# A change to a kernel

A Trainium2 kernel in raw Bass. Each change is traced through the code before it is run; then its result is given, and at the end why.

## The inputs

From the reference program:

~~~python
D_MODEL = 1024
BATCH = 1
SEQ = 1024
DEPTH = 1
D_MIX = D_MODEL
D_CONV = D_MIX // 2
CONV_GROUPS = 8
D_GLA = D_MIX - D_CONV
GLA_HEADS = 4
HEAD_V = D_GLA // GLA_HEADS
HEAD_K = HEAD_V // 2
D_GLA_K = GLA_HEADS * HEAD_K
GATE_RANK = 16
GATE_NORMALIZER = 16.0
CHUNK = 64
D_FF = 2816
CONV_WIDTH = 3
EPS = 1e-6
SPLIT_SIZES = (D_CONV, D_CONV, D_CONV,
               D_GLA_K, D_GLA_K, D_GLA, D_GLA,
               GATE_RANK, GATE_RANK)
D_IN = sum(SPLIT_SIZES)
N_MIXERS = 2
RMS_EPS = 1e-6
MLA_HEADS = 8
QK_NOPE_DIM = 128
QK_ROPE_DIM = 64
V_HEAD_DIM = 128
Q_LORA_RANK = 384
KV_LORA_RANK = 256
ROPE_THETA = 10000.0
Q_BLOCK = 128
MLA_WIDTH = MLA_HEADS * V_HEAD_DIM
MLA_QK_DIM = QK_NOPE_DIM + QK_ROPE_DIM
MLA_IN_WIDTH = Q_LORA_RANK + KV_LORA_RANK + QK_ROPE_DIM + MLA_WIDTH
HYENA_WIDTH = D_MODEL
HYENA_ORDER = 2
SHORT_CONV = 3
POS_EMB_DIM = 33
POS_BANDS = (POS_EMB_DIM - 1) // 2
FILTER_HIDDEN = 64
N_DIRS = 2
DECAY_TARGET = 1e-2
FAST_DECAY_PCT = 0.3
def setup_inputs(seed=0):
    out = dict(first_inputs(seed))
    for name, value in second_inputs(seed + 1).items():
        if name != "x":
            out[name + "_2"] = value
    return out
def setup_inputs(seed=0):
    import zlib
    import numpy as np
    out = dict(_drawn_inputs(seed))
    spreads = {}
    factors = {'gate_bias_fwd': 4.613,
     'gate_bias_bwd': 4.299,
     'l0_norm_2': 8.0,
     'l0_q_norm_2': 8.0,
     'l0_kv_norm_2': 8.0,
     'final_norm_2': 5.9}
    for name, (base, spread) in spreads.items():
        noise = np.random.default_rng([zlib.crc32(name.encode()), seed]).standard_normal(out[name].shape)
        drawn = base * np.exp(spread * noise) if base else spread * noise
        out[name] = jnp.asarray(drawn.astype(out[name].dtype))
    for name, factor in factors.items():
        out[name] = (out[name] * factor).astype(out[name].dtype)
    return out
~~~

## The kernel

This version passes the check below. Parts that the changes do not touch are left out, as marked.

~~~python
from contextlib import ExitStack
import concourse.bass as bass
from concourse import mybir
ACT = mybir.ActivationFunctionType
ALU = mybir.AluOpType
AX = mybir.AxisListType
F32 = mybir.dt.float32
F32R = mybir.dt.float32r
U8 = mybir.dt.uint8
P = 128
T = 1024
HT = 512
D = 1024
KT = D // P
# ... lines 15 to 28 left out
RING = 3
STG = 2
U_CONV = 13
U_OUT = 25
U_FF = 33
U_LOOP = U_FF + 4
U_L0 = 99
# ... lines 36 to 38 left out
C_PRE, C_POST, C_FPRE, C_FPOST, C_L0, C_FIN = (KT * n for n in range(6))
# ... lines 40 to 46 left out
def block_kernel(nc, xT, w_units, cols, w_gate, cos_t, sin_t, ident_t, mask_t, outT):
    ctx = ExitStack()
    with ctx:
        def sem(name):
            return ctx.enter_context(nc.semaphore(name))
# ... lines 52 to 63 left out
        ones = sb("ones", [P, P])
# ... lines 65 to 69 left out
        rstd = sb("rstd", [P, T])
        root = sb("root", [P, T])
        sq = sb("sq", [P, 2, T])
# ... lines 73 to 80 left out
        yo, = over(("yo", [P, KT, T], F32))
# ... lines 82 to 101 left out
        ah, al, cc, uu = over(("ah", [P, 4, T], F32R), ("al", [P, 4, T], F32R), ("cc", [P, 2, T], F32),
# ... lines 103 to 110 left out
        psum = ctx.enter_context(nc.psum_tensor("psum", [P, 8, HT], F32))
        def bank(n):
            return psum[:, n, :]
        def slot(n):
            return psum[:, 2 * n:2 * n + 2, :].rearrange("p a b -> p (a b)")
# ... lines 116 to 121 left out
        def chunk_kv(c):
            q = c // 2
            return bank(4 + 2 * (c % 2) + q // 4)[:, q % 4 * P:q % 4 * P + P]
        w_loaded = [sem(f"w_loaded{i}") for i in range(STG)]
        w_high, w_split = sem("w_high"), sem("w_split")
        unit_done = sem("unit_done")
        col_in, const_in, x_in = sem("col_in"), sem("const_in"), [sem(f"x_in{k}") for k in range(KT)]
        ones_set, m01_set, pad_set = sem("ones_set"), sem("m01_set"), sem("pad_set")
        mask_set = sem("mask_set")
        h_hi, h_lo, sq_ready, sq_used = sem("h_hi"), sem("h_lo"), sem("sq_ready"), sem("sq_used")
        root_ready, rstd_ready, evac = sem("root_ready"), sem("rstd_ready"), sem("evac")
        go_silu, spilled = sem("go_silu"), [sem(f"spilled{j}") for j in range(3)]
        gate_done, gate_fn, la_ready, cum_ready = sem("gate_done"), sem("gate_fn"), sem("la_ready"), sem("cum_ready")
        prod_ready, conv_mid, conv_sum = sem("prod_ready"), sem("conv_mid"), sem("conv_sum")
        ya_hi, ya_lo = sem("ya_hi"), sem("ya_lo")
        q_in, k_in, v_in, g_in = sem("q_in"), sem("k_in"), sem("v_in"), sem("g_in")
        exp_qk, to_last, exp_last, prep_done = sem("exp_qk"), sem("to_last"), sem("exp_last"), sem("prep_done")
        kout_ready = sem("kout_ready")
        kt_done, vt_done, kot_ready, vv_ready = sem("kt_done"), sem("vt_done"), sem("kot_ready"), sem("vv_ready")
# ... lines 141 to 147 stand in the diff
        down_done, down_evac = sem("down_done"), sem("down_evac")
        rope_in, rope_part, kp_sum, kp_hi, kp_lo = sem("rope_in"), sem("rope_part"), sem("kp_sum"), sem("kp_hi"), sem("kp_lo")
        csq_ready, cacc_step, csum_done, c_root, c_rstd = sem("csq_ready"), sem("cacc_step"), sem("csum_done"), sem("c_root"), sem("c_rstd")
        c_norm, c_hi, c_lo = sem("c_norm"), sem("c_hi"), sem("c_lo")
        gate_silu, gate_out = sem("gate_silu"), [sem(f"gate_out{j}") for j in range(3)]
        piece_done, piece_hi, piece_out = sem("piece_done"), sem("piece_hi"), sem("piece_out")
        qp_part, qp_sum, qp_hi, qp_lo = sem("qp_part"), sem("qp_sum"), sem("qp_hi"), sem("qp_lo")
        s_done, s_max, s_bias, s_exp = sem("s_done"), sem("s_max"), sem("s_bias"), sem("s_exp")
        s_inv, p_ready, t_done, pt_hi, pt_lo = sem("s_inv"), sem("p_ready"), sem("t_done"), sem("pt_hi"), sem("pt_lo")
        pv_done, og_ready = sem("pv_done"), sem("og_ready")
        gate_in, head_out = [sem(f"gate_in{g}") for g in range(2)], [sem(f"head_out{g}") for g in range(2)]
        o_in, oh_ready, ol_ready = [sem("o_in0"), sem("o_in1")], sem("oh_ready"), sem("ol_ready")
        res_in, half_done, y_scaled = [sem(f"res_in{m}") for m in range(KT)], sem("half_done"), sem("y_scaled")
        fin_half, out_half = sem("fin_half"), sem("out_half")
        fsq_ready, facc_step, fin_ready, out_done = sem("fsq_ready"), sem("facc_step"), sem("fin_ready"), sem("out_done")
# ... lines 163 to 166 left out
        PIECES = (
# ... lines 168 to 170 left out
        AHEAD = ("K0", "K1", "N0", "R0")
        PAIR = len(PIECES[0]) + len(PIECES[1])
        def pieces(pair, par, step, place, last):
            base, found = pair * PAIR + (len(AHEAD) + len(PIECES[0]) * par), []
# ... lines 175 to 183 left out
        def _(sync):
            def load(u, s, reuse):
                if reuse is not None:
                    sync.wait_ge(w_split, reuse)
# ... lines 188 to 196 left out
            for k in range(KT):
                sync.wait_ge(fin_half, k + 1)
                sync.dma_start(outT[k, :, 0:HT], y3[:, k, 0:HT]).then_inc(out_half, DMA)
            sync.wait_ge(out_half, KT * DMA)
        @block.gpsimd
        def _(pool):
            pool.memset(ones[:, :], 1.0)
# ... lines 204 to 211 left out
            def split(u, s, slot_, loaded, used):
                pool.wait_ge(w_loaded[s], loaded)
                if used is not None:
                    pool.wait_ge(unit_done, used)
                pool.tensor_tensor(wh[:, slot_], wstage[:, s], ones[:, :].unsqueeze(1).to_broadcast([P, 8, P]),
                                   ALU.mult).then_inc(w_high, 1)
                pool.wait_ge(w_high, u + 1)
                pool.tensor_tensor(wl[:, slot_], wstage[:, s], wh[:, slot_].bitcast(F32),
                                   ALU.subtract).then_inc(w_split, 1)
            for u in range(6):
                split(u, u % STG, u % RING, DMA * (u // STG + 1), u - RING + 1 if u >= RING else None)
            main = NU // 6
            with pool.Fori(1, main) as i:
                for j in range(6):
                    split(i * 6 + j, j % STG, j % RING, i * (3 * DMA) + DMA * (j // STG + 1),
# ... lines 227 to 233 stand in the diff
        @block.tensor
        def _(pe):
            SPLIT = ((wh, 0), (wh, 1), (wl, 0))
            def products(out, wslot, b, x, xk, start, stop):
                for n, (w, part) in enumerate(SPLIT):
                    for half in range(2):
                        t = slice(half * HT, half * HT + HT)
                        mm = pe.matmul(out[:, t], w[:, wslot, b, :], x[part][:, xk, t],
                                       start=start and n == 0, stop=stop and n == 2)
                return mm
            def unit(out, wslot, x):
                for k in range(KT):
                    mm = products(out, wslot, k, x, k, k == 0, k == KT - 1)
                mm.then_inc(unit_done, 1)
            def first_units(wslots, n):
                for k in range(KT):
                    pe.wait_ge(h_lo, n * KT + k + 1)
                    for j, wslot in enumerate(wslots):
                        mm = products(slot(j), wslot, k, (hh, hl), k, k == 0, k == KT - 1)
                        if k == KT - 1:
                            mm.then_inc(unit_done, 1)
                    pe.wait_ge(sq_ready, n * KT + k + 1)
                    sums(slot(3), sq[:, k % 2, :], k == 0, k == KT - 1).then_inc(sq_used, 1)
            def sums(out, x, start=True, stop=True):
                for half in range(2):
# ... lines 259 to 264 stand in the diff
            first_units((0,), 0)
            def spilled_units(i):
                for j in range(3):
                    pe.wait_ge(w_split, i * 3 + (j + 2))
                    if isinstance(i, int):
                        if j == 2:
                            pe.wait_ge(evac, 1)
                    else:
                        pe.wait_ge(evac, i * 3 + (j - 1))
                    unit(slot((1 + j) % 3), (1 + j) % 3, H)
# ... lines 275 to 278 left out
            for g in range(HEADS):
                pe.wait_ge(evac, 11 + g)
                for half in range(2):
                    t = slice(half * HT, half * HT + HT)
                    mm = pe.matmul(slot((13 + g) % 3)[:, t], wg[:, g, :], lr[:, t], start=True, stop=True)
                mm.then_inc(gate_done, 1)
            with pe.Fori(0, 4) as j:
                for r in range(3):
                    pe.wait_ge(w_split, j * 3 + (U_CONV + r + 1))
                    pe.wait_ge(evac, j * 3 + (15 + r))
                    unit(slot((17 + r) % 3), (U_CONV + r) % RING, H)
            def gla_scores(h):
# ... lines 291 to 294 left out
                else:
                    pe.wait_ge(evac, 29)
# ... lines 297 to 323 left out
            def gla_output(h):
# ... lines 325 to 329 left out
                for n in range(TT):
# ... lines 331 to 333 left out
                    for c in (2 * n, 2 * n + 1):
                        tok = slice(c * CH, (c + 1) * CH)
# ... lines 336 to 339 left out
                sums(slot(0), sq[:, 0, :]).then_inc(osum_done, 1)
# ... lines 341 to 345 left out
            Y = [((yah, yal), k) for k in range(4)] + [((ybh, ybl), k) for k in range(4)]
            def out_unit(m, wslot, pslot):
                pe.wait_ge(w_split, m + (U_OUT + 1))
                if not isinstance(m, int):
                    pe.wait_ge(evac, m + 27)
                for k, (x, xk) in enumerate(Y):
                    if isinstance(m, int) and m == 0:
                        if k == 0:
                            pe.wait_ge(ya_lo, 4)
                        if k >= 4:
                            pe.wait_ge(yb_lo, k - 3)
# ... lines 357 to 376 stand in the diff
                for m in range(KT):
                    if not isinstance(groups, int) or groups or m >= 2:
                        pe.wait_ge(down_evac, groups * KT + (m - 1))
                    for kk in range(2):
                        mm = products(slot(2 + m % 2), (wslot + kk) % RING, m, (ah, al), 2 * buf + kk,
                                      kk == 0, kk == 1)
                    if m < KT - 1:
                        mm.then_inc(down_done, 1)
                    else:
                        mm.then_inc(unit_done, 2)
            def ff_group(i, d, first):
# ... lines 388 to 409 stand in the diff
                if j >= 3:
                    pe.wait_ge(evac, 37 + j - 2)
                unit(slot(j % 3), j % RING, H)
            def gate_unit(m, r):
# ... lines 414 to 420 stand in the diff
                pe.wait_ge(cacc_step, (QT, CT)[n])
                if n:
                    pe.wait_ge(c_root, 1)
                sums(slot(3), acc[:, :]).then_inc(csum_done, 1)
# ... lines 425 to 427 left out
            pe.wait_ge(evac, 51)
            pe.wait_ge(c_lo, CT)
            pe.wait_ge(kp_lo, 1)
            def project(out, wslot, b0, tiles, half):
                t = slice(half * HT, half * HT + HT)
                for n, k in enumerate(tiles):
                    for m, (w, x) in enumerate(((wh, ch), (wh, cl), (wl, ch))):
# ... lines 435 to 437 left out
            def piece(number, kind, bk, out_before, pair, par):
                ahead = kind in AHEAD
                u = U_ATT + (1 if kind[0] == "V" else (2, 3)[par] if ahead else 2 * par)
                pe.wait_ge(w_split, pair * 3 + (u + 1))
# ... lines 442 to 515 left out
            def last_products(m, k, halves=(0, 1)):
                for n in range(3):
                    w, part = SPLIT[n]
# ... lines 519 to 523 left out
            def first_heads(m, ks):
                pe.wait_ge(w_split, U_LAST + m + 1)
# ... lines 526 to 528 left out
                if ks[-1] == KT - 1:
                    mm.then_inc(unit_done, 1)
# ... lines 531 to 544 left out
            for m in range(2, KT - 1):
                pe.wait_ge(w_split, U_LAST + m + 1)
                if m >= 3:
                    pe.wait_ge(evac, 51 + m - 2)
                for k in range(KT):
                    mm = last_products(m, k)
# ... lines 551 to 567 stand in the diff
            for k in range(KT):
                act.dma_start(xin[:, k, :], xT[k]).then_inc(x_in[k], DMA)
            act.dma_start(wg[:, :, :], w_gate).then_inc(const_in, DMA)
            act.dma_start(idn[:, :], ident_t).then_inc(const_in, DMA)
            act.dma_start(rstd[:, 0:2 * P], mask_t).then_inc(const_in, DMA)
            def high_and_square(src, gain, n, k):
                act.activation(hh[:, k, :], src, ACT.Copy, scale=col[:, gain + k:gain + k + 1]).then_inc(h_hi, 1)
                if n * KT + k >= 2:
                    act.wait_ge(sq_used, n * KT + k - 1)
# ... lines 577 to 582 stand in the diff
                high_and_square(xin[:, k, :], C_PRE, 0, k)
            act.wait_ge(sq_used, KT)
            act.wait_ge(ones_set, 1)
            take_root(root[:, :], slot(3), D, None, root_ready)
            def spills(i):
                for j in range(3):
                    act.wait_ge(evac, i * 3 + (j + 2))
# ... lines 590 to 595 left out
            act.wait_ge(rstd_ready, 1)
            for g in range(HEADS):
                z = sq[:, g % 2, :]
                act.wait_ge(evac, 14 + g)
                if g:
                    act.wait_ge(la_ready, g)
                act.activation(root[:, :], z, ACT.Abs).then_inc(gate_fn, 1)
                act.wait_ge(gate_fn, 3 * g + 1)
                act.activation(root[:, :], root[:, :], ACT.Exp, scale=-1.0).then_inc(gate_fn, 1)
                act.wait_ge(gate_fn, 3 * g + 2)
                act.activation(root[:, :], root[:, :], ACT.Ln, bias=1.0).then_inc(gate_fn, 1)
# ... lines 607 to 621 left out
            with act.Fori(0, 4) as j:
# ... lines 623 to 626 left out
                act.activation(yah[:, j, :], conv[:, :], ACT.Copy).then_inc(ya_hi, 1)
# ... lines 628 to 634 left out
            def decay_q(h):
                e1, e2 = ((qk0, qk1)[h % 2][:, n, :] for n in range(2))
                if h < 2:
                    act.wait_ge(unit_done, U_OUT)
                act.activation(e1, cum[:, h, :], ACT.Exp, scale=1 / 16)
                act.activation(e2, cum[:, h, :], ACT.Exp, scale=-1 / 16).then_inc(exp_qk, 1)
            def turned_kv(h):
# ... lines 642 to 644 left out
                act.activation(kot[:, :], slot(1), ACT.Copy).then_inc(kot_ready, 1)
# ... lines 646 to 649 left out
                act.activation(vv[:, h % 2, :], slot(1), ACT.Copy).then_inc(vv_ready, 1)
# ... lines 651 to 657 left out
            for h in range(HEADS):
# ... lines 659 to 665 left out
                act.activation(ty[:, :], slot(0), ACT.Copy)
                act.activation(sq[:, 0, :], slot(0), ACT.Square).then_inc(osq_ready, 1)
# ... lines 668 to 670 left out
                take_root(root[:, :], slot(0), P, None, oroot)
                act.wait_ge(o_norm, 3 * h + 3)
                act.activation(ybh[:, h, :], ty[:, :], ACT.Copy).then_inc(yb_hi, 1)
# ... lines 674 to 676 left out
                act.dma_start(xr[:, k, :], xT[k]).then_inc(xr_in[k], DMA)
            def out_tile(m, b):
                act.wait_ge(unit_done, m + (U_OUT + 1))
                act.activation(yo[:, m, :], slot((b + 1) % 3), ACT.Copy)
                if not isinstance(m, int) or m >= 2:
# ... lines 682 to 691 stand in the diff
                    act.dma_start(dest[k], yo[:, k, :]).then_inc(res_out, DMA)
                    if k + 2 < KT:
                        act.dma_start(xr[:, k % 2, :], source[k + 2]).then_inc(xr_in[k % 2], DMA)
                    high_and_square(yo[:, k, :], gain, n, k)
                act.wait_ge(sq_used, (n + 1) * KT)
                take_root(root[:, :], slot(3), D, None, root_ready)
            residual(1, C_FPRE, xT, resid1)
            def ff_pair(p, b):
                act.wait_ge(tap_sum, p * 6 + 3)
                act.activation(cc[:, 0, :], cc[:, 0, :], ACT.Silu).then_inc(act_silu, 1)
                act.wait_ge(a_mul, p + 1)
                act.activation(ah[:, b, :], cc[:, 1, :], ACT.Copy).then_inc(a_hi, 1)
            ff_pair(0, 0)
            ff_pair(1, 1)
            def ff_group(i, d, first):
                for j in range(2):
                    if not first:
                        act.wait_ge(unit_done, i * 12 + (U_LOOP + 6 * d - 6 + 0))
                    ff_pair(i * 4 + (2 * (1 + d) + j), 2 * ((1 + d) % 2) + j)
            ff_group(0, 0, True)
            ff_group(0, 1, False)
            with act.Fori(1, 5) as i:
                ff_group(i, 0, False)
                ff_group(i, 1, False)
# ... lines 716 to 728 stand in the diff
            act.wait_ge(kp_sum, 1)
            act.activation(kph[:, :], root[:, :], ACT.Copy).then_inc(kp_hi, 1)
            for n in range(CT):
                act.wait_ge(evac, 39 + n)
                if n >= 2:
                    act.wait_ge(cacc_step, n - 1)
                act.activation(sq[:, n % 2, :], cq[:, n, :], ACT.Square).then_inc(csq_ready, 1)
            def gate_tile(m, r):
                act.wait_ge(evac, m + 44)
# ... lines 738 to 740 left out
            for n in range(2):
# ... lines 742 to 745 left out
                take_root(root[:, :], slot(3), (QR, KVR)[n], None, c_root)
                for k in (range(QT), range(QT, CT))[n]:
# ... lines 748 to 750 left out
                    act.activation(ch[:, k, :], cq[:, k, :], ACT.Copy).then_inc(c_hi, 1)
# ... lines 752 to 755 left out
            def piece(number, kind, bk, out_before, pair, par):
                if kind[0] == "R":
                    g = int(kind[1])
                    act.wait_ge(qp_sum, pair * 4 + (2 * par + g + (3 if kind in AHEAD else 1)))
                    act.activation(qhi[:, :], rope[:, 0, :], ACT.Copy).then_inc(qp_hi, 1)
# ... lines 761 to 769 left out
                act.activation(out, bank(bk), ACT.Copy).then_inc(piece_hi, 1)
# ... lines 771 to 853 left out
            for g in range(2):
                t = slice(g * HT, g * HT + HT)
                act.wait_ge(og_ready, 2 * MH - 1 + g)
                act.activation(head_parts(7)[0][:, t], root[:, t], ACT.Copy).then_inc(oh_ready, 1)
# ... lines 858 to 860 left out
            for m in range(KT - 1):
                act.wait_ge(evac, 52 + m)
                if m >= 2:
                    act.wait_ge(facc_step, m - 1)
                act.activation(sq[:, m % 2, :], y3[:, m, :], ACT.Square).then_inc(fsq_ready, 1)
                act.activation(y3[:, m, :], y3[:, m, :], ACT.Copy,
                               scale=col[:, C_FIN + m:C_FIN + m + 1]).then_inc(y_scaled, 1)
            for half in range(2):
                t = slice(half * HT, half * HT + HT)
                act.wait_ge(evac, 51 + KT + half)
                act.wait_ge(facc_step, KT - 2)
# ... lines 872 to 879 stand in the diff
            act.wait_ge(out_done, KT * DMA)
        @block.vector
        def _(dve):
            f32 = lambda ap: ap.bitcast(F32)
            def inverse(n):
# ... lines 885 to 890 stand in the diff
                                         ALU.mult, ALU.subtract).then_inc(h_lo, 1)
            def scaled(out, src, signal):
                dve.tensor_tensor(out, src, rstd[0:out.shape[0], :], ALU.mult).then_inc(signal, 1)
            for k in range(KT):
                low_of(xin[:, k, :], C_PRE, 0, k)
            dve.wait_ge(const_in, 3 * DMA)
            for n in range(4):
                dve.tensor_copy(mask[:, :, n * P:(n + 1) * P],
                                rstd[:, 0:2 * P].rearrange("p (a b) -> p a b", a=2)).then_inc(mask_set, 1)
            dve.wait_ge(mask_set, 4)
            inverse(1)
            dve.wait_ge(unit_done, 1)
            scaled(lr[:, :], slot(0)[0:32, :], evac)
            dve.memset(prod[:, 0:1], 0.0)
            dve.memset(prod[:, T + 1:T + 2], 0.0).then_inc(pad_set, 1)
            def spills(i):
                for j in range(3):
                    dve.wait_ge(unit_done, i * 3 + (j + 2))
                    if not isinstance(i, int):
                        dve.wait_ge(spilled[j], i * DMA)
                    scaled(spill[:, j, :], slot((1 + j) % 3), evac)
# ... lines 912 to 915 left out
            for g in range(HEADS):
                z = sq[:, g % 2, :]
                dve.wait_ge(gate_done, g + 1)
                dve.tensor_scalar(z, slot((13 + g) % 3), col[:, C_BIAS + g:C_BIAS + g + 1], None,
                                  ALU.add).then_inc(evac, 1)
                dve.wait_ge(gate_fn, 3 * g + 3)
                dve.scalar_tensor_tensor(z, z, 0.0, root[:, :], ALU.min, ALU.subtract).then_inc(la_ready, 1)
                dve.wait_ge(la_ready, g + 1)
                dve.tensor_tensor_scan(cum[0:CH, g, :], m01[0:CH, :], z[0:CH, :], 0.0, ALU.mult,
                                       ALU.add).then_inc(cum_ready, 1)
                dve.tensor_tensor_scan(cum[CH:P, g, ::-1], m01[CH:P, ::-1], z[CH:P, ::-1], 0.0, ALU.mult,
                                       ALU.add).then_inc(cum_ready, 1)
            dve.wait_ge(pad_set, 1)
            with dve.Fori(0, 4) as j:
                tap = lambda n: col[:, bass.ds(j * 3 + (C_CA + n), 1)]
                dve.wait_ge(unit_done, j * 3 + (U_CONV + 1))
                scaled(gc[:, :], slot(2), evac)
                dve.wait_ge(unit_done, j * 3 + (U_CONV + 2))
                scaled(prod[:, 1:T + 1], slot(0), evac)
                dve.wait_ge(evac, j * 3 + 19)
# ... lines 936 to 976 left out
            def masked(h, s):
# ... lines 978 to 982 left out
                dve.copy_predicated(scb[:, :], mask[:, 1, :], bank(3)).then_inc(sc_masked, 1)
                dve.wait_ge(sc_masked, 2 * h + s + 1)
                dve.tensor_tensor(sc[:, s * HT:(s + 1) * HT], scf[:, :], scb[:, :], ALU.add).then_inc(sc_ready, 1)
            def states(h):
# ... lines 987 to 990 left out
                for n in range(NCH - 1):
                    for way, rows, c, to in ((0, slice(0, CH), n, n + 1),
# ... lines 993 to 995 left out
                        dve.scalar_tensor_tensor(spv[rows, to, :], spv[rows, c, :],
                                                 dec[rows, h % 2, c:c + 1], chunk_kv(c)[rows, :], ALU.mult,
                                                 ALU.add).then_inc(state_step, 1)
            def head_norm(h):
                dve.wait_ge(oroot, h + 1)
                dve.reciprocal(rstd[:, :], root[:, :]).then_inc(o_norm, 1)
                dve.wait_ge(o_norm, 3 * h + 1)
                dve.tensor_tensor(ty[:, :], ty[:, :], rstd[:, :], ALU.mult).then_inc(o_norm, 1)
# ... lines 1004 to 1023 left out
                    prepare_q(h + 2)
                head_norm(h)
            def add_squares(out, src, m, signal, count):
                if m == 0:
                    dve.tensor_copy(out, src).then_inc(signal, 1)
# ... lines 1029 to 1037 stand in the diff
                        c = (n - 1) * KT + k
                        dve.scalar_tensor_tensor(yo[:, k, :], yo[:, k, :], col[:, post + k:post + k + 1],
                                                 rstd[:, :], ALU.mult, ALU.mult).then_inc(res_scaled, 1)
                        dve.wait_ge(res_scaled, c + 1)
                        dve.wait_ge(xr_in[k % 2], DMA * (4 * (n - 1) + k // 2 + 1))
                        dve.tensor_tensor(yo[:, k, :], yo[:, k, :], xr[:, k % 2, :],
# ... lines 1044 to 1063 stand in the diff
                        dve.wait_ge(tap_sum, p * 6 + (3 * s + n // 2 + 1))
                        dve.scalar_tensor_tensor(cc[:, s, :], uu[:, s, n:n + T], tap(s, n), cc[:, s, :], ALU.mult,
                                                 ALU.add).then_inc(tap_sum, 1)
                between(0)
                dve.wait_ge(tap_sum, p * 6 + 6)
                dve.wait_ge(act_silu, p + 1)
                dve.tensor_tensor(cc[:, 1, :], cc[:, 1, :], cc[:, 0, :], ALU.mult).then_inc(a_mul, 1)
                between(1)
                dve.wait_ge(a_hi, p + 1)
# ... lines 1073 to 1079 stand in the diff
                else:
                    dve.wait_ge(unit_done, base + 2)
                dve.tensor_tensor(yo[:, m, :], yo[:, m, :], slot(2 + m % 2), ALU.add).then_inc(down_evac, 1)
            def ff_group(i, d):
                base = i * 12 + (U_LOOP + 6 * d)
                for j in range(2):
                    ff_pair(i * 4 + (2 * (1 + d) + j), 2 * ((1 + d) % 2) + j, base + 2 * j,
                            (lambda m: down(base + 4, i * 2 + d, m)) if j else nothing)
                for m in range(2, KT):
                    down(base + 4, i * 2 + d, m)
# ... lines 1090 to 1106 stand in the diff
                dve.tensor_tensor(tmp[64:P, :], src[0:64, :], sinv[0:64, :], ALU.mult).then_inc(parts, 1)
                dve.wait_ge(parts, count)
                dve.tensor_tensor(out, out, tmp, ALU.add).then_inc(signal, 1)
            dve.wait_ge(rope_in, 2 * DMA)
            dve.wait_ge(unit_done, U_L0 + 1)
            scaled(acc[:, :], slot(0), evac)
            dve.wait_ge(evac, 38)
            rotate(acc[:, :], cost[:, :], sint[:, :], root[:, :], sq[:, 0, :], rope_part, 1, kp_sum, qp_part)
            dve.wait_ge(kp_hi, 1)
            dve.tensor_tensor(kpl[:, :], root[:, :], f32(kph[:, :]), ALU.subtract).then_inc(kp_lo, 1)
            dve.wait_ge(kp_lo, 1)
            for n in range(CT):
                dve.wait_ge(unit_done, U_L0 + n + 2)
                scaled(cq[:, n, :], slot((1 + n) % 3), evac)
                dve.wait_ge(csq_ready, n + 1)
                if n in (0, QT):
                    if n:
                        dve.wait_ge(csum_done, 1)
                    dve.tensor_copy(acc[:, :], sq[:, n % 2, :]).then_inc(cacc_step, 1)
                else:
                    dve.wait_ge(cacc_step, n)
                    dve.tensor_tensor(acc[:, :], acc[:, :], sq[:, n % 2, :], ALU.add).then_inc(cacc_step, 1)
            def gate_tile(m):
                dve.wait_ge(unit_done, U_L0 + 7 + m)
# ... lines 1131 to 1134 left out
            for n in range(2):
                gate_tile(n)
                dve.wait_ge(c_root, n + 1)
                dve.reciprocal(root[:, :], root[:, :]).then_inc(c_rstd, 1)
                dve.wait_ge(c_rstd, n + 1)
                for k in (range(QT), range(QT, CT))[n]:
                    dve.scalar_tensor_tensor(cq[:, k, :], cq[:, k, :], col[:, C_CN + k:C_CN + k + 1],
                                             root[:, :], ALU.mult, ALU.mult).then_inc(c_norm, 1)
# ... lines 1143 to 1146 left out
            def low(dst, src, high_, count, wait, signal):
                dve.wait_ge(wait, count)
                dve.tensor_tensor(dst, src, f32(high_), ALU.subtract).then_inc(signal, 1)
            def piece(number, kind, bk, out_before, pair, par):
# ... lines 1151 to 1162 left out
                if kind[0] == "K":
                    part = slice(half * HT, half * HT + HT)
# ... lines 1165 to 1183 left out
            def inverse_sum(pair, par, n):
                c = pair * 16 + (8 * par + n)
                dve.wait_ge(s_exp, c + 1)
                dve.reciprocal(stat[:, n % 4, 3:4], stat[:, n % 4, 2:3]).then_inc(s_inv, 1)
# ... lines 1188 to 1191 left out
            def gated(pair, par, g):
# ... lines 1193 to 1196 left out
                dve.tensor_tensor(root[:, t], bank(6), rstd[:, t], ALU.mult).then_inc(og_ready, 1)
            def head_pair(pair, first, last):
                for par in range(2):
                    before = (pair, 0) if par else (pair - 1, 1)
                    for n in range(8):
# ... lines 1202 to 1210 left out
                        elif not (first and par == 0):
# ... lines 1212 to 1217 left out
            def head_low(k):
                low(head_parts(k)[1], sq[:, k % 2, :], head_parts(k)[0], k + 1, oh_ready, ol_ready)
            for number, kind in enumerate(AHEAD):
# ... lines 1221 to 1229 left out
            for g in range(2):
                if g:
                    gated(3, 1, 1)
                t = slice(g * HT, g * HT + HT)
                low(head_parts(7)[1][:, t], root[:, t], head_parts(7)[0][:, t], MH + g, oh_ready, ol_ready)
            for m in range(KT - 1):
# ... lines 1236 to 1242 stand in the diff
                t = slice(half * HT, half * HT + HT)
# ... lines 1244 to 1255 stand in the diff
def _units(np, inputs):
    def up(w, cols):
        return w[:, cols].reshape(KT, P, P).transpose(1, 0, 2)
    def blocks(parts):
# ... lines 1260 to 1263 left out
    ranks = np.zeros((D, P), w.dtype)
# ... lines 1265 to 1348 left out
~~~

## The check

Each version is built for the chip and then run in the instruction-level simulator with its race detector on. The run must end, and the outputs must be finite and agree with the reference within bounds. A version can fail by a data race, a semaphore race, a deadlock, NaN or inf, wrong values, a read of memory that it has not written, or a refusal by the build. The simulator fills memory that was never written with NaN and refuses most reads of bytes that still belong to an earlier tile.

## Change 1, to the kernel above

~~~diff
--- before.py
+++ after.py
@@ -141,7 +141,8 @@
         kv_done, state_step, sc_done, sc_masked = sem("kv_done"), sem("state_step"), sem("sc_done"), sem("sc_masked")
         sc_ready, o_done, osq_ready, osum_done = sem("sc_ready"), sem("o_done"), sem("osq_ready"), sem("osum_done")
         oroot, o_norm, yb_hi, yb_lo = sem("oroot"), sem("o_norm"), sem("yb_hi"), sem("yb_lo")
-        acc_step, sum_done = sem("acc_step"), sem("sum_done")
+        acc_step, half_sum, half_root, half_rstd = sem("acc_step"), sem("half_sum"), sem("half_root"), sem("half_rstd")
+        half_tile = sem("half_tile")
         xr_in, res_scaled, res_ready, res_out = [sem("xr_in0"), sem("xr_in1")], sem("res_scaled"), sem("res_ready"), sem("res_out")
         yo_zero, up_evac, tap_sum = sem("yo_zero"), sem("up_evac"), sem("tap_sum")
         act_silu, a_mul, a_hi, a_lo = sem("act_silu"), sem("a_mul"), sem("a_hi"), sem("a_lo")
@@ -227,7 +228,7 @@
                           i * 6 + (j - RING + 1))
             for u in range(6 * main, NU):
                 split(u, u % STG, u % RING, DMA * (u // STG + 1), u - RING + 1)
-            pool.wait_ge(rstd_ready, 6)
+            pool.wait_ge(half_rstd, 5)
             for k in range(KT):
                 pool.wait_ge(y_scaled, k + 1)
                 pool.tensor_tensor(y3[:, k, 0:HT], y3[:, k, 0:HT], rstd[:, 0:HT], ALU.mult).then_inc(fin_half, 1)
@@ -259,6 +260,9 @@
                     t = slice(half * HT, half * HT + HT)
                     mm = pe.matmul(out[:, t], ones[:, :], x[:, t], start=start, stop=stop)
                 return mm
+            def sum_half(half, n):
+                pe.matmul(bank(n), ones[:, :], root[:, half * HT:half * HT + HT], start=True,
+                          stop=True).then_inc(half_sum, 1)
             H = (hh, hl)
             pe.wait_ge(ones_set, 1)
             pe.wait_ge(w_split, 1)
@@ -357,20 +361,32 @@
                     mm = products(slot(pslot), wslot, k, x, xk, k == 0, k == KT - 1)
                 mm.then_inc(unit_done, 1)
             out_unit(0, U_OUT % RING, 1)
-            out_unit(1, (U_OUT + 1) % RING, 2)
             with pe.Fori(0, 2) as i:
                 for r in range(3):
-                    out_unit(i * 3 + (2 + r), (U_OUT + 2 + r) % RING, r)
-            pe.wait_ge(acc_step, 8)
-            sums(slot(3), root[:, :]).then_inc(sum_done, 1)
+                    out_unit(i * 3 + (1 + r), (U_OUT + 1 + r) % RING, (2 + r) % 3)
+            pe.wait_ge(w_split, U_FF)
+            pe.wait_ge(evac, 27 + KT - 1)
+            for half in range(2):
+                t = slice(half * HT, half * HT + HT)
+                for k, (x, xk) in enumerate(Y):
+                    if half and k == KT // 2:
+                        pe.wait_ge(acc_step, KT)
+                        sum_half(0, 6)
+                    for n, (w, part) in enumerate(SPLIT):
+                        mm = pe.matmul(bank(4 + half), w[:, (U_FF - 1) % RING, k, :], x[part][:, xk, t],
+                                       start=k == 0 and n == 0, stop=k == KT - 1 and n == 2)
+                mm.then_inc(unit_done if half else half_done, 1)
+            pe.wait_ge(acc_step, KT + 1)
+            sum_half(1, 7)
             pe.wait_ge(w_split, U_FF + 2)
             pe.wait_ge(evac, 37)
-            pe.wait_ge(root_ready, 2)
+            pe.wait_ge(half_root, 2)
             first_units((U_FF % RING, (U_FF + 1) % RING), 1)
             for j in range(2, 4):
                 pe.wait_ge(w_split, U_FF + j + 1)
-                pe.wait_ge(up_evac, j - 1)
-                unit(slot(j % 2), (U_FF + j) % RING, H)
+                if j == 3:
+                    pe.wait_ge(root_ready, 2)
+                unit(slot(j), (U_FF + j) % RING, H)
             def down(base, buf, groups, wslot=(U_LOOP + 4) % RING):
                 pe.wait_ge(w_split, base + 2)
                 pe.wait_ge(a_lo, groups * 2 + 2)
@@ -388,22 +404,39 @@
                 base = i * 12 + (U_LOOP + 6 * d)
                 for j in range(4):
                     pe.wait_ge(w_split, base + (j + 1))
-                    pe.wait_ge(up_evac, i * 8 + (4 * (1 + d) + j - 1))
+                    pe.wait_ge(up_evac, j + 1 if first and j < 2 else i * 8 + (4 * (1 + d) + j - 1))
                     unit(slot(j % 2), (U_LOOP + j) % RING, H)
-                if first:
-                    pe.wait_ge(root_ready, 3)
                 down(base + 4, d % 2, i * 2 + d)
             ff_group(0, 0, True)
             ff_group(0, 1, False)
             with pe.Fori(1, 5) as i:
                 ff_group(i, 0, False)
                 ff_group(i, 1, False)
-            down(U_LOOP + 60, 0, 10, (U_LOOP + 60) % RING)
-            pe.wait_ge(acc_step, 16)
-            sums(slot(3), root[:, :]).then_inc(sum_done, 1)
+            pe.wait_ge(w_split, U_L0)
+            pe.wait_ge(a_lo, 22)
+            for half in range(2):
+                t = slice(half * HT, half * HT + HT)
+                for m in range(KT):
+                    if half and m == 3:
+                        pe.wait_ge(up_evac, 44)
+                        pe.wait_ge(acc_step, 2 * KT + 1)
+                        sum_half(0, 0)
+                    c = half * KT + m
+                    pe.wait_ge(down_evac, 10 * KT + (-1 if c < 2 else max(0, c - 3)))
+                    for kk in range(2):
+                        for n, (w, part) in enumerate(SPLIT):
+                            mm = pe.matmul(bank(4 + m % 4), w[:, (U_LOOP + 60 + kk) % RING, m, :],
+                                           (ah, al)[part][:, kk, t], start=kk == 0 and n == 0,
+                                           stop=kk == 1 and n == 2)
+                    if c < 2 * KT - 1:
+                        mm.then_inc(down_done, 1)
+                    else:
+                        mm.then_inc(unit_done, 2)
+            pe.wait_ge(acc_step, 3 * KT + 1)
+            sum_half(1, 1)
             pe.wait_ge(w_split, U_L0 + 2)
             pe.wait_ge(up_evac, 44)
-            pe.wait_ge(root_ready, 4)
+            pe.wait_ge(half_root, 4)
             first_units((0, 1), 2)
             for j in range(2, 6):
                 pe.wait_ge(w_split, U_L0 + j + 1)
@@ -414,7 +447,7 @@
                 pe.wait_ge(w_split, m + (U_L0 + 7))
                 pe.wait_ge(evac, m + 41)
                 unit(slot(r), r, H)
-            pe.wait_ge(root_ready, 5)
+            pe.wait_ge(root_ready, 3)
             for m in range(2):
                 gate_unit(m, m)
             for n in range(2):
@@ -551,17 +584,15 @@
                 mm.then_inc(unit_done, 1)
             pe.wait_ge(w_split, NU)
             pe.wait_ge(evac, 51 + KT - 3)
-            def last_sum(half):
-                t = slice(half * HT, half * HT + HT)
-                pe.wait_ge(facc_step, KT + half)
-                pe.matmul(slot(3)[:, t], ones[:, :], root[:, t], start=True, stop=True).then_inc(sum_done, 1)
             for half in range(2):
                 for k in range(KT):
-                    if half and k == KT - 2:
-                        last_sum(0)
+                    if half and k == KT // 2:
+                        pe.wait_ge(facc_step, KT)
+                        sum_half(0, 6)
                     mm = last_products(KT - 1, k, (half,))
                 mm.then_inc(half_done, 1)
-            last_sum(1)
+            pe.wait_ge(facc_step, KT + 1)
+            sum_half(1, 7)
         @block.scalar
         def _(act):
             act.dma_start(col[:, :], cols).then_inc(col_in, DMA)
@@ -577,6 +608,9 @@
                 act.activation(sq[:, k % 2, :], src, ACT.Square).then_inc(sq_ready, 1)
             def take_root(out, src, count, done, signal):
                 act.activation(out, src, ACT.Sqrt, bias=epsc[:, :], scale=1.0 / count).then_inc(signal, 1)
+            def half_roots(half, n, count):
+                act.wait_ge(half_sum, count)
+                take_root(root[:, half * HT:half * HT + HT], bank(n), D, None, half_root)
             act.wait_ge(col_in, DMA)
             for k in range(KT):
                 act.wait_ge(x_in[k], DMA)
@@ -682,10 +716,16 @@
                     act.wait_ge(acc_step, m - 1)
                 act.activation(sq[:, b % 2, :], slot((b + 1) % 3), ACT.Square).then_inc(evac, 1)
             act.wait_ge(yb_lo, HEADS)
-            for m in range(KT):
+            for m in range(KT - 1):
                 out_tile(m, m)
-            act.wait_ge(sum_done, 1)
-            take_root(root[:, :], slot(3), D, None, root_ready)
+            for half in range(2):
+                t = slice(half * HT, half * HT + HT)
+                act.wait_ge(*((unit_done, U_FF) if half else (half_done, 1)))
+                act.activation(yo[:, KT - 1, t], bank(4 + half), ACT.Copy)
+                if half == 0:
+                    act.wait_ge(acc_step, KT - 2)
+                act.activation(sq[:, 1, t], bank(4 + half), ACT.Square).then_inc(evac if half else half_tile, 1)
+                half_roots(half, 6 + half, half + 1)
             def residual(n, gain, source, dest):
                 for k in range(KT):
                     act.wait_ge(res_ready, (n - 1) * KT + k + 1)
@@ -716,13 +756,17 @@
             act.wait_ge(res_out, KT * DMA)
             for k in range(2):
                 act.dma_start(xr[:, k, :], resid1[k]).then_inc(xr_in[k], DMA)
-            for m in range(KT):
-                act.wait_ge(down_evac, 10 * KT + m + 1)
-                if m >= 2:
-                    act.wait_ge(acc_step, KT + m - 1)
-                act.activation(sq[:, m % 2, :], yo[:, m, :], ACT.Square).then_inc(fsq_ready, 1)
-            act.wait_ge(sum_done, 2)
-            take_root(root[:, :], slot(3), D, None, root_ready)
+            for half in range(2):
+                t = slice(half * HT, half * HT + HT)
+                for m in range(KT):
+                    c = half * KT + m
+                    if c == KT + 4:
+                        half_roots(0, 0, 3)
+                    act.wait_ge(down_evac, 10 * KT + c + 1)
+                    if m >= 2:
+                        act.wait_ge(acc_step, KT + c)
+                    act.activation(sq[:, m % 2, t], yo[:, m, t], ACT.Square).then_inc(fsq_ready, 1)
+            half_roots(1, 1, 4)
             act.dma_start(cost[:, :], cos_t).then_inc(rope_in, DMA)
             act.dma_start(sint[:, :], sin_t).then_inc(rope_in, DMA)
             residual(2, C_L0, resid1, resid2)
@@ -872,8 +916,7 @@
                 act.activation(sq[:, (KT - 1) % 2, t], y3[:, KT - 1, t], ACT.Square).then_inc(fsq_ready, 1)
                 act.activation(y3[:, KT - 1, t], y3[:, KT - 1, t], ACT.Copy,
                                scale=col[:, C_FIN + KT - 1:C_FIN + KT]).then_inc(y_scaled, 1)
-                act.wait_ge(sum_done, 3 + half)
-                take_root(root[:, t], slot(3)[:, t], D, None, root_ready)
+                half_roots(half, 6 + half, 5 + half)
             for k in range(KT):
                 act.wait_ge(fin_ready, k + 1)
                 act.dma_start(outT[k, :, HT:T], y3[:, k, HT:T]).then_inc(out_done, DMA)
@@ -885,6 +928,10 @@
                 dve.wait_ge(root_ready, n)
                 dve.reciprocal(rstd[:, :], root[:, :]).then_inc(rstd_ready, 1)
                 dve.wait_ge(rstd_ready, n)
+            def half_inverse(half, count):
+                dve.wait_ge(half_root, count)
+                t = slice(half * HT, half * HT + HT)
+                dve.reciprocal(rstd[:, t], root[:, t]).then_inc(half_rstd, 1)
             def low_of(src, gain, n, k):
                 dve.wait_ge(h_hi, n * KT + k + 1)
                 dve.scalar_tensor_tensor(hl[:, k, :], src, col[:, gain + k:gain + k + 1], f32(hh[:, k, :]),
@@ -1029,9 +1076,15 @@
                 else:
                     dve.wait_ge(signal, count)
                     dve.tensor_tensor(out, out, src, ALU.add).then_inc(signal, 1)
-            for m in range(KT):
+            for m in range(KT - 1):
                 dve.wait_ge(evac, 30 + m)
                 add_squares(root[:, :], sq[:, m % 2, :], m, acc_step, m)
+            dve.wait_ge(acc_step, KT - 1)
+            for half in range(2):
+                t = slice(half * HT, half * HT + HT)
+                dve.wait_ge(*((evac, 37) if half else (half_tile, 1)))
+                dve.tensor_tensor(root[:, t], root[:, t], sq[:, 1, t], ALU.add).then_inc(acc_step, 1)
+                half_inverse(half, 1 + half)
             def residual(n, post, gain):
                 for k in range(KT + 1):
                     if k < KT:
@@ -1044,20 +1097,20 @@
                                           ALU.add).then_inc(res_ready, 1)
                     if k:
                         low_of(yo[:, k - 1, :], gain, n, k - 1)
+            dve.wait_ge(half_rstd, 2)
+            residual(1, C_POST, C_FPRE)
             inverse(2)
-            residual(1, C_POST, C_FPRE)
-            inverse(3)
             dve.memset(uu[:, :, 0:1], 0.0)
             dve.memset(uu[:, :, T + 1:T + 2], 0.0).then_inc(pad_set, 1)
             dve.wait_ge(pad_set, 3)
             dve.wait_ge(res_out, KT * DMA)
             dve.memset(yo[:, :, :], 0.0).then_inc(yo_zero, 1)
             dve.wait_ge(yo_zero, 1)
-            def ff_pair(p, b, base, between):
+            def ff_pair(p, b, base, between, first=0):
                 tap = lambda s, n: col[:, bass.ds(p * 6 + (C_CF + 3 * s + n), 1)]
                 for s in range(2):
                     dve.wait_ge(unit_done, base + (s + 1))
-                    scaled(uu[:, s, 1:T + 1], slot(s), up_evac)
+                    scaled(uu[:, s, 1:T + 1], slot(first + s), up_evac)
                     dve.wait_ge(up_evac, p * 2 + (s + 1))
                     dve.tensor_scalar(cc[:, s, :], uu[:, s, 1:T + 1], tap(s, 1), None, ALU.mult).then_inc(tap_sum, 1)
                     for n in (0, 2):
@@ -1073,7 +1126,7 @@
                 dve.tensor_tensor(al[:, b, :], cc[:, 1, :], f32(ah[:, b, :]), ALU.subtract).then_inc(a_lo, 1)
             nothing = lambda m: None
             ff_pair(0, 0, U_FF, nothing)
-            ff_pair(1, 1, U_FF + 2, nothing)
+            ff_pair(1, 1, U_FF + 2, nothing, 2)
             def down(base, groups, m):
                 if m < KT - 1:
                     dve.wait_ge(down_done, groups * 7 + (m + 1))
@@ -1090,17 +1143,32 @@
             with dve.Fori(0, 5) as i:
                 ff_group(i, 0)
                 ff_group(i, 1)
-            for m in range(KT):
-                down(U_LOOP + 60, 10, m)
-            for m in range(KT):
-                dve.wait_ge(fsq_ready, m + 1)
+            def last_squares(c):
+                half, m = c // KT, c % KT
+                t = slice(half * HT, half * HT + HT)
+                dve.wait_ge(fsq_ready, c + 1)
                 if m:
-                    add_squares(root[:, :], sq[:, m % 2, :], m, acc_step, KT + m)
+                    dve.wait_ge(acc_step, KT + 1 + c)
+                    dve.tensor_tensor(root[:, t], root[:, t], sq[:, m % 2, t], ALU.add).then_inc(acc_step, 1)
                 else:
-                    dve.tensor_copy(root[:, :], sq[:, 0, :]).then_inc(acc_step, 1)
-            inverse(4)
+                    dve.tensor_copy(root[:, t], sq[:, 0, t]).then_inc(acc_step, 1)
+            for c in range(2 * KT):
+                half, m = c // KT, c % KT
+                t = slice(half * HT, half * HT + HT)
+                if c < 2 * KT - 1:
+                    dve.wait_ge(down_done, 70 + c + 1)
+                else:
+                    dve.wait_ge(unit_done, U_L0)
+                dve.tensor_tensor(yo[:, m, t], yo[:, m, t], bank(4 + m % 4), ALU.add).then_inc(down_evac, 1)
+                if c:
+                    last_squares(c - 1)
+                if c == KT + 5:
+                    half_inverse(0, 3)
+            last_squares(2 * KT - 1)
+            half_inverse(1, 4)
+            dve.wait_ge(half_rstd, 4)
             residual(2, C_FPOST, C_L0)
-            inverse(5)
+            inverse(3)
             def rotate(src, cosv, sinv, out, tmp, parts, count, signal, mid):
                 dve.tensor_tensor(out, src, cosv, ALU.mult).then_inc(mid, 1)
                 dve.tensor_tensor(tmp[0:64, :], src[64:P, :], sinv[64:P, :], ALU.mult)
@@ -1236,7 +1304,7 @@
                 dve.wait_ge(unit_done, U_LAST + m + 1)
                 dve.wait_ge(res_in[m], DMA)
                 dve.tensor_tensor(y3[:, m, :], slot(m % 3), res[:, m, :], ALU.add).then_inc(evac, 1)
-                dve.wait_ge(fsq_ready, KT + m + 1)
+                dve.wait_ge(fsq_ready, 2 * KT + m + 1)
                 add_squares(root[:, :], sq[:, m % 2, :], m, facc_step, m)
             dve.wait_ge(res_in[KT - 1], DMA)
             for half in range(2):
@@ -1244,12 +1312,11 @@
                 dve.wait_ge(half_done, half + 1)
                 dve.tensor_tensor(y3[:, KT - 1, t], slot((KT - 1) % 3)[:, t], res[:, KT - 1, t],
                                   ALU.add).then_inc(evac, 1)
-                dve.wait_ge(fsq_ready, 2 * KT + half)
+                dve.wait_ge(fsq_ready, 3 * KT + half)
                 dve.wait_ge(facc_step, KT - 1)
                 dve.tensor_tensor(root[:, t], root[:, t], sq[:, (KT - 1) % 2, t], ALU.add).then_inc(facc_step, 1)
-                dve.wait_ge(root_ready, 6 + half)
-                dve.reciprocal(rstd[:, t], root[:, t]).then_inc(rstd_ready, 1)
-            dve.wait_ge(rstd_ready, 7)
+                half_inverse(half, 5 + half)
+            dve.wait_ge(half_rstd, 6)
             for k in range(KT):
                 dve.wait_ge(y_scaled, k + 1 if k < KT - 1 else KT + 1)
                 dve.tensor_tensor(y3[:, k, HT:T], y3[:, k, HT:T], rstd[:, HT:T], ALU.mult).then_inc(fin_ready, 1)
~~~

### Trace

1. Hunks in order.
   - Semaphores: `sum_done` goes; `half_sum`, `half_root`, `half_rstd`, `half_tile` arrive. `half_done` stays as declared.
   - Pool waits `half_rstd` 5.
   - PE gets `sum_half(half, n)`: a 512-column sum of `root` into bank n.
   - Output projection: units 1..6 in the loop, unit 7 split into banks 4 and 5, sums in banks 6 and 7, and a new increment of `half_done`.
   - FF start: units 2 and 3 go to slots 2 and 3; `up_evac` waits change.
   - Last down group: 16 half tiles in banks 4 to 7, sums in banks 0 and 1.
   - `root_ready` is renumbered 1..3; the final norm uses `sum_half` into banks 6 and 7.
   - ACT and DVE get matching half loops; `fsq_ready` offsets grow by 8.

2. Output units. `out_unit(i * 3 + (1 + r), ..., (2 + r) % 3)` gives m=1 slot 2, m=2 slot 0, m=3 slot 1, m=6 slot 1, which is (m+1)%3, as in `out_tile`. The wait is `evac, m + 27`: m=3 waits 30, the evacuation of tile 0 in slot 1; m=6 waits 33, that of tile 3. m=1 now waits 28, which is below the 29 that `gla_scores` already waited for. Tile 7 uses banks 4 and 5 (slot 2), last held by tile 4, and waits 34, tile 4's evacuation. `unit_done` gets 7 from m=0..6 and 1 from half 1, reaching 33 = `U_FF`. The weights are unit 32, covered by `w_split, U_FF`.

3. Can the tile-7 chain deadlock? ACT waits `half_done` 1, which PE posts after half 0. It squares into `sq[:, 1, t]` after `acc_step` 6, when tile 5's square has been consumed, and posts `half_tile`. DVE adds, making `acc_step` 8. PE, at k=4 of half 1, waits 8 and sums into bank 6. ACT takes the root, and DVE waits `half_root` 1 before turning to half 1. Half 1 follows with `acc_step` 9 and `half_sum` 2. The chain moves forward, and ACT's root write comes after PE's read of `root`.

4. FF start. `first_units` waits `half_root` 2, so banks 6 and 7 have been read before its squares land in slot 3. j=2 writes slot 2, whose tile 7 left at `evac` 37. j=3 writes slot 3 after `root_ready` 2, the second increment of the renumbered semaphore, which reads slot 3. DVE's second pair reads `slot(first + s)` with `first=2`. In the first group j=0,1 wait `up_evac` 1 and 2, j=2,3 wait 5 and 6. `down` then waits `a_lo` 2, after both starting pairs, so slots 2 and 3 are free.

5. Last down group, c = 0..15. Waits on `down_evac`: c=0 and 1 wait 79 (group 9's m=6 has left slot 2), c=2 and 3 wait 80, c=4 waits 81 (c=0 has left bank 4), c=15 waits 92 (c=11 has left bank 7). DVE waits `down_done` 71..85, then `unit_done` 99 = `U_L0`: 97 + 2. `acc_step` stands at 9; square c brings it to 10+c, so PE's 17 and 25 fit. PE's sum before c=11 needs square 7, which DVE consumes after tile 8, already issued. ACT's `half_roots(0, 0, 3)` at c=12 follows that sum. DVE waits `half_root` 3 at c=13 after consuming square 12, which ACT issues after the root. No cycle appears. Banks 0 and 1 are free at `up_evac` 44, and both are read before `half_root` 4.

6. Final counts. `fsq_ready` has 16 before the last stage, so m=0 waits 17 and the halves wait 24 and 25. `half_sum`, `half_root` and `half_rstd` run 5 and 6 there; Pool's 5 covers `rstd[:, 0:HT]`. These agree.

7. `half_done` in the final stage. Could its count be stale? The new line `mm.then_inc(unit_done if half else half_done, 1)` raises it to 1 in the output projection. No line resets it. The last stage keeps `mm.then_inc(half_done, 1)` for each half, so its values are now 2 and 3. The DVE line is unchanged: `dve.wait_ge(half_done, half + 1)`, that is, 1 and 2. In the version before, the only printed increments were these two, which matches its waits of 1 and 2.

   For half 0, DVE's wait was met long ago. It then reads `slot((KT - 1) % 3)[:, t]`, slot 1, bank 2, while PE writes bank 2 in `last_products(KT - 1, k, (0,))`. For half 1 the wait of 2 is met by PE's half 0 completing; DVE may read bank 3 while PE writes half 1 there.

8. Does another wait order DVE behind PE's half 0? Just before, DVE waits `fsq_ready` 2·KT+7. That comes from ACT's square of `y3[:, 6, :]`, which follows DVE's own evacuation of unit 6, which follows `unit_done` `U_LAST+7`. That proves only unit 6. PE issues unit 7 after it and signals its half 0 only through `half_done`. `res_in[KT - 1]` is a load of the residual and says nothing of PE's unit 7. So nothing orders the read after the write. The Trainium skill's PSUM page says that a TensorE write and a VectorE read of one bank and quadrant at the same time raise a collision, with no arbitration in hardware.

9. What follows from the early read? Slot 1 may still hold unit 4's result or a partial sum, so the final tile's values would also be wrong. There is no hang: DVE goes ahead early, and PE's wait on `facc_step` 8 is merely met sooner. The bytes have been written before, so a never-written read does not apply.

10. Weighing. The earlier changes close on their counts. The fault is that the shared `half_done` now carries three increments while DVE still waits 1 and 2. The unordered access exists on every schedule and precedes the output comparison, so the race detector should report PE's write against DVE's read in bank 2 before values are compared. The forecast is a data race in the last unit's first half.

Verdict before the run: it fails with a data race (chance of passing: 3 in 100).

### Result

The version failed with a data race.

~~~text
PsumBankConflict: PSUM bank conflict (core 0): DVE READ(psum) and the earlier PE WRITE(psum) both use PSUM bank 2, partitions 0-31, and nothing orders them: the earlier instruction is PE instruction #8252 and engine DVE is only synchronized with PE instructions through #8232.
Prior Instruction I-6066 :  PE Matmult out=[dt.float32@psum_set+1024:[[4096, 128], [1, 512]]] in=[dt.float32r@knl_set+1024:[[2048, 128], [1, 512]], dt.float32r@wh_set+768:[[3072, 128], [1, 128]]] start_tensor_calc=False stop_tensor_calc=False tile_size=(128, 128) tile_position=(0, 0) 
Current Instruction I-9431 : DVE TensorTensor wait:S[half_done]>=1 out=[dt.float32@y3_set+7168:[[8192, 128], [1, 512]]] in=[dt.float32@psum_set+1024:[[4096, 128], [1, 512]], dt.float32@res_set+7168:[[8192, 128], [1, 512]]] op=AluOpType.add  update:S[evac]++1
~~~

## Trying a fix

Steps 7 and 8 found this: the DVE read waits `half_done` >= 1, already met by the output projection's new increment, while PE #8252 still writes bank 2. DVE knows PE only through #8232. Waits of 2 and 3 match the final-stage increments.

~~~diff
--- before.py
+++ after.py
@@ -1310,5 +1310,5 @@
             for half in range(2):
                 t = slice(half * HT, half * HT + HT)
-                dve.wait_ge(half_done, half + 1)
+                dve.wait_ge(half_done, half + 2)
                 dve.tensor_tensor(y3[:, KT - 1, t], slot((KT - 1) % 3)[:, t], res[:, KT - 1, t],
                                   ALU.add).then_inc(evac, 1)
~~~

`half + 2` makes DVE wait for PE's own half of the last unit, in bank 2 and then bank 3. PE posts count 2 before its wait on `facc_step` 8, so no cycle arises; count 3 follows count 2 on PE, so the wait stays exact. The remaining `fsq_ready`, `half_sum`, `half_root` and `half_rstd` counts agree. The main risk is wrong values in an earlier stage, which the stopped run never compared. Chance of passing: 92 in 100.

The patched version passed the check.

The run confirms that waits of 2 and 3 close the fault and that no later stage fails behind it; it does not test the two halves' waits apart, and the patched version was not run on a chip. The patch cures the fault: each DVE read follows the PE half that wrote its bank. It gives up no part of the change and no overlap that was safe. The printed lines show no other wait to mend.

## Why change 1 failed

A wait for at least a count orders a read behind a write only if the count cannot be reached without an increment that comes after that write. This follows from how the wait counts. The PSUM page, as step 8 says, gives the harm of the unordered pair. Before the change, the last unit's two increments were the only printed ones on `half_done`, so waits of 1 and 2 matched them. A chip could be harmed too: a stale or partial tile if the read comes early, and `PSUM_COLLISION` where the two accesses meet (not run).

The trace in hindsight. The forecast was right. Step 7 decided it: the count "its values are now 2 and 3" set against waits of 1 and 2. Step 8 closed the other possible orderings, and step 10 named the pair of accesses that was reported. The statement that no line resets `half_done` rested partly on left-out lines; the one-line repair bears it out. The patched version differs by that line alone and passes, so the counts of steps 2 to 6 raised no fault in the simulator. Step 9's stale values were not run.

To carry over. When a change adds an increment to a semaphore that a later stage already uses, recount every later wait on it by absolute value; an extra early increment lets each of those waits whose count is not raised pass one event too soon.
